# A change to a kernel

A Trainium2 kernel in raw Bass. Each change is traced through the code before it is run; then its result is given, and at the end why.

## The inputs

From the reference program:

~~~python
D_MODEL = 1024
BATCH = 1
SEQ = 1024
DEPTH = 1
DEC_BATCH = 1
DEC_SEQ = 64
PAST_LEN = 128
CHUNK = 64
HEAD_DIM = 64
MIX_WIDTH = D_MODEL
W_A = MIX_WIDTH // 2
W_B = MIX_WIDTH - W_A
H_A = W_A // HEAD_DIM
H_B = W_B // HEAD_DIM
N_PREV_CHUNKS = 8
BAND_CHUNKS = N_PREV_CHUNKS + 1
BAND_PAST = N_PREV_CHUNKS * CHUNK
REL_CLIP = 128
N_REL = 2 * REL_CLIP + 1
Q_BLOCK = 128
N_GROUPS = 4
EXPERTS_PER_GROUP = 8
N_EXPERTS = N_GROUPS * EXPERTS_PER_GROUP
TOP_K_IN_GROUP = 2
D_EXPERT = D_MODEL // 4
IN_COLS = 3 * W_A + H_A + 3 * W_B
SPLITS = (W_A, 2 * W_A, 3 * W_A, 3 * W_A + H_A, 3 * W_A + H_A + W_B, 3 * W_A + H_A + 2 * W_B)
N_MOD = 6
RMS_EPS = 1e-6
ATTN_SCALE = HEAD_DIM ** -0.5
FORGET_BIAS_INIT = 3.0
kernel_name = 'hymba_fox_chunkband_hmoe_stream_step'
~~~

## The kernel

This version passes the check below. Parts that the changes do not touch are left out, as marked.

~~~python
from contextlib import ExitStack
import concourse.bass as bass
from concourse import mybir
F32 = mybir.dt.float32
F32R = mybir.dt.float32r
I32 = mybir.dt.int32
ALU = mybir.AluOpType
ACT = mybir.ActivationFunctionType
AX = mybir.AxisListType
P = 128
D = 1024
NC = D // P
SEQ, DEC, PAST = 1024, 64, 128
NT = SEQ // P
TOK = SEQ + DEC
HD = 64
PAIRS = 4
UNITS = 2 * (NT + 1)
KEYS = SEQ + PAST + DEC
BAND_TILES = 5
BAND = BAND_TILES * P
NG, EPG, NE = 4, 8, 32
NR = NG + NE
DE = 256
# ... lines 25 to 38 stand in the diff
SCALE = HD ** -0.5
EPS = 1e-6
NEG = -1e30 / SCALE
FAR = 1 << 20
BIG = 1e38
V_C, V_BADA, V_NMIX, V_ONORM, V_NFFN, V_END = 0, 16, 64, 72, 80, 88
K_ID, K_ONES = 0, P
K_PRIG = 2 * P
K_PRIE = K_PRIG + NG
K_BASE = K_PRIE + NE
# ... lines 49 to 57 stand in the diff
SH1, SC1, G1, SH2, SC2, G2 = range(6)
HALVES = 12
GROUP = 32
# ... lines 61 to 67 left out
def rows_of(t):
    return DEC if isinstance(t, int) and t == NT else P
# ... lines 70 to 76 left out
def rep(ap, dim, n):
    a = ap.unsqueeze(dim)
    shape = list(a.shape)
    shape[dim] = n
    return a.to_broadcast(shape)
class Scope:
# ... lines 83 to 85 left out
    def sb(self, name, shape, dt=F32):
        return self.ctx.enter_context(self.nc.sbuf_tensor(f"{self.name}_{name}_sb", shape, dt))
    def ps(self, name, shape, dt=F32):
        return self.ctx.enter_context(self.nc.psum_tensor(f"{self.name}_{name}_ps", shape, dt))
    def sem(self, name):
        self.sems.append(self.ctx.enter_context(self.nc.semaphore(f"{self.name}_{name}_sem")))
        return self.sems[-1]
class Own:
    def __init__(self, eng, sem, base=0):
        self.eng, self.sem, self.base, self.n = eng, sem, base, 0
    def __call__(self, ins, wait=True):
        ins.then_inc(self.sem, 1)
        self.n += 1
        if wait:
            self.eng.wait_ge(self.sem, self.base + self.n)
def build(nc, a, o):
    with ExitStack() as ctx:
        keep = Scope(nc, ctx, "keep")
        consts = keep.sb("consts", [P, K_END])
# ... lines 105 to 110 left out
        k = dict(
            waited=waited,
            consts=consts, vecs=vecs, mod=mod, rows_all=rows_all,
            w_out_ld=keep.sem("w_out_ld"), gates_ld=keep.sem("gates_ld"),
            forget=nc.dram_tensor("forget_bias", (8, KEYS), F32, kind="Internal").ap(),
            h2=nc.dram_tensor("h2_rows", (TOK, D), F32, kind="Internal").ap(),
            lists=nc.dram_tensor("lists", (LISTS, 4), I32, kind="Internal").ap(),
# ... lines 118 to 122 left out
        def place(name, at, shape, dt=F32):
# ... lines 124 to 146 left out
                attention(nc, Scope(nc, c, "att"), a, o, k, hT, w_split)
        with ExitStack() as c:
# ... lines 149 to 157 stand in the diff
                return nc.alloc_sbuf_tensor_at(name, shape, dt, offset=late + FLOAT * at)
            k["a_gu"] = place_late("a_gu", 0, [P, SLOTS, NC, 2 * DE])
            k["b_gu"][0] = place_late("b_gu0", SLOTS * GU, [P, NC, 2 * DE])
            k["first_rows"] = place_late("first_rows", 0, [P, SLOTS * GU // D, D])
            k["mix_oT"] = [[place_late(f"mix_oT_{n}{j}", GU + (2 * m + j) * D, [P, NC, P], F32R) for j in range(2)]
# ... lines 163 to 173 left out
def modulation_rows(pe, w, sc, out):
    parts = P // GROUP
    for kc in range(NC):
        first = GROUP * (kc % parts)
        ins = pe.matmul(out[first:first + GROUP, :], sc[:, kc, :], w[:, kc, :], start=(kc < parts), stop=(kc >= NC - parts))
    return ins
def modulate_in(nc, s, a, o, k, hT, w_split):
    consts, vecs, mod, wide = k["consts"], k["vecs"], k["mod"], k["wide"]
    h_hi, h_lo = hT
    TILES = NT + 1
# ... lines 184 to 222 left out
    def _(sp):
# ... lines 224 to 229 left out
        sp.dma_start(consts[:, :], a["consts"][:, 0:K_END]).then_inc(c_ld, 16)
# ... lines 231 to 247 left out
        entries = k["lists"].rearrange("(p n) c -> p (n c)", p=P)
        sp.dma_start(entries[:, 0:D], far).then_inc(k["far_stored"], 16)
        sp.dma_start(entries[:, D:LISTS // P * 4], far[:, 0:LISTS // P * 4 - D]).then_inc(k["far_stored"], 16)
# ... lines 251 to 397 left out
        own = Own(dve, own_dve)
# ... lines 399 to 462 left out
    first = n % PAIRS * P + (512 if banded(n) else 0)
# ... lines 464 to 467 left out
    first = max(0, t - BAND_TILES + 1) if band else 0
# ... lines 469 to 472 left out
TILES = NT + 1
# ... lines 474 to 479 left out
def attention(nc, s, a, o, k, hT, w_parts):
    consts, rows_all, vecs, mod = k["consts"], k["rows_all"], k["vecs"], k["mod"]
# ... lines 482 to 535 left out
        s.sem(n) for n in ("gates_stored", "wo_ld", "wo_upper", "wo_split", "wo_stored"))
    o_ready, oT_out, back_ready, rden_done, o_out = (
        s.sem(n) for n in ("o_ready", "oT_out", "back_ready", "rden_done", "o_out"))
# ... lines 539 to 541 left out
        blocks = len(keys[n][at])
# ... lines 543 to 550 left out
        first = SEQ - prompt.shape[0]
        begin, end = max(lo, first), min(hi, SEQ)
        cols = slice(n % PAIRS * P, n % PAIRS * P + P)
# ... lines 554 to 563 left out
        for at in range(TILES):
# ... lines 565 to 579 left out
        return at, rows_of(at), kb, sum(b[1] for b in kb), TILES * n + at
# ... lines 581 to 596 left out
        def group(n):
            return "b" if banded(n) else "a"
# ... lines 599 to 672 left out
        for sem in k["past"]:
# ... lines 674 to 767 left out
        own = Own(pool, norm_own)
# ... lines 769 to 955 left out
        last = None
# ... lines 957 to 1104 left out
    def _(act):
# ... lines 1106 to 1125 left out
        def exp(n, at, h):
            t, r, kb, wide, u = tile(n, at)
            act.wait_ge(max_done, 2 * u + h + 1)
            act.activation(probs[h][0:r, 0:wide], probs[h][0:r, 0:wide], ACT.Exp,
                           bias=nmax[0:r, 2 * at + h:2 * at + h + 1], scale=-1.0,
                           accum_out=denom[0:r, 2 * at + h:2 * at + h + 1]).then_inc(exp_done, 1)
        def columns_out(n, at):
            t, r, _, _, u = tile(n, at)
            act.wait_ge(o_ready, u + 1)
            act.activation(oT[:, 0:r], o_ps[:, 0:r], ACT.Copy).then_inc(oT_out, 1)
# ... lines 1136 to 1148 left out
        def head_squares(n, at):
            t, r, _, _, u = tile(n, at)
# ... lines 1151 to 1157 left out
            first = pair_columns(n).start
            for h in range(2):
                ins = act.activation(squares[0:r, h, :], rows_all[0:r, t, first + HD * h:first + HD * h + HD], ACT.Square,
                                     accum_out=head_ms[0:r, n % 2, 2 * at + h:2 * at + h + 1])
            ins.then_inc(head_sums, 1)
        own = Own(act, own_act)
        def magnitudes():
            own(act.activation(e_rows[0], z, ACT.Abs), wait=False)
            own(act.activation(e_rows[1], z_end, ACT.Abs))
        def log_terms():
            own(act.activation(e_rows[0], e_rows[0], ACT.Exp, scale=-1.0), wait=False)
# ... lines 1169 to 1171 left out
        def late_out(n):
            act.wait_ge(k["mrow_ready"], n + 1)
            act.wait_ge(k["mod_ready"], n - 1)
            act.activation(mod_rows[n % 2], late_row_ps[n % 2], ACT.Copy).then_inc(k["mrow_out"], 1)
# ... lines 1176 to 1185 left out
        last = None
        for n in range(ALL):
            for at in range(TILES):
# ... lines 1189 to 1201 left out
                last = n, at
        rows_out(*last)
        head_squares(*last)
def mix_out(nc, s, a, o, k):
    consts, rows_all, route = k["consts"], k["rows_all"], k["route"]
    waited = k["waited"]
    ident = consts[:, K_ID:K_ID + P]
    ones = consts[:, K_ONES:K_ONES + P]
    w_hi, w_lo = k["w_out_home"]
    g1, sh2, a2 = k["gate_home"]
    w_r = s.sb("w_r", [P, NC, NR])
    b_r = s.sb("b_r", [P, NR])
    earlier = s.sb("earlier", [P, P])
    half = s.sb("minus_half", [P, 1])
    oT_hi, oT_lo = k["mix_oT"]
    y, h2, x = k["mix_rows"]
    h2T = k["mix_h2T"]
    ms, rstd = s.sb("ms", [P, 1]), s.sb("rstd", [P, 1])
    lg = s.sb("lg", [P, 2, NR])
    gmax = s.sb("gmax", [P, 2])
    dg, eg, pri_g, pen = (s.sb(n, [P, 2, NG]) for n in ("dg", "eg", "pri_g", "pen"))
    gsum, best_g, best_e = (s.sb(n, [P, 2]) for n in ("gsum", "best_g", "best_e"))
    em, em2, pri_e, picked = (s.sb(n, [P, 2, NE]) for n in ("em", "em2", "pri_e", "picked"))
    top = s.sb("top", [P, 2, 8])
    oh = s.sb("oh", [P, 2, 2, NE])
    dv, ev, den = (s.sb(n, [P, 2]) for n in ("dv", "ev", "den"))
    before = s.sb("before", [P, NE])
    slot = s.sb("slot", [P, 2, NE])
# ... lines 1230 to 1240 stand in the diff
    lg_ps, pos_ps = s.ps("lg", [P, 2, 256]), s.ps("pos", [P, 512])
    ld, zeroed, half_set, x_ld = s.sem("ld"), s.sem("zeroed"), s.sem("half_set"), s.sem("x_ld")
    oT_ready, oT_upper, oT_out = s.sem("oT_ready"), s.sem("oT_upper"), s.sem("oT_out")
    y_ready, y_used = s.sem("y_ready"), s.sem("y_used")
    x1_done, xsq_done, ms_done, rstd_done = (s.sem(n) for n in ("x1_done", "xsq_done", "ms_done", "rstd_done"))
    scaled_h2, h2_ready = s.sem("scaled_h2"), s.sem("h2_ready")
    h2_stored = s.sem("h2_stored")
    h2T_ready, h2T_out, lg_ready, lg_used = s.sem("h2T_ready"), s.sem("h2T_out"), s.sem("lg_ready"), s.sem("lg_used")
# ... lines 1249 to 1262 stand in the diff
    def _(sp):
        def load_x(t):
# ... lines 1265 to 1268 left out
        load_x(0)
        sp.dma_start(w_r[:, :, :], a["w_r"]).then_inc(ld, 16)
# ... lines 1271 to 1276 stand in the diff
            r = rows_of(t)
            if t + 1 < TILES:
                load_x(t + 1)
            else:
# ... lines 1281 to 1286 stand in the diff
    @block.gpsimd
    def _(pool):
        pool.memset(half[:, :], -0.5).then_inc(half_set, 1)
        pool.memset(entry[:, :, :, :], 0).then_inc(zeroed, 1)
        pool.memset(before[:, :], 0.0).then_inc(zeroed, 1)
# ... lines 1292 to 1298 stand in the diff
                                        entry[0:r, j, pick, :], None, bounds_check=LISTS - 1, oob_is_err=False)\
                    .then_inc(listed, 16)
        for t in range(TILES):
            r = rows_of(t)
            if not late(t):
                pool.wait_ge(x_ld, 16 * (t + 1))
# ... lines 1305 to 1307 left out
            pool.tensor_tensor(rstd[0:r, :], ms[0:r, :], half[0:r, :], ALU.pow).then_inc(rstd_done, 1)
# ... lines 1309 to 1319 stand in the diff
            r = rows_of(t)
            if t:
                pe.wait_ge(oT_out, t)
            for c in range(NC):
                ins = pe.transpose(oT_ps[:, c, 0:r], rows_all[0:r, t, c * P:(c + 1) * P], ident[0:r, 0:r])
            ins.then_inc(oT_ready, 1)
        def project(t, n):
            r, j = rows_of(t), t % 2
            cols = slice(512 * n, 512 * n + 512)
# ... lines 1329 to 1338 left out
        def transpose_h(t):
            r = rows_of(t)
            pe.wait_ge(h2_ready, t + 1)
            if t:
                pe.wait_ge(h2T_out, t)
            for c in range(NC):
# ... lines 1345 to 1374 stand in the diff
        pe.wait_ge(k["w_out_ld"], 32)
        for t in range(TILES):
# ... lines 1377 to 1384 left out
            if t >= 2:
                route(t - 2)
# ... lines 1387 to 1397 stand in the diff
            lane = slice(BLOCK * m, BLOCK * m + BLOCK)
            pe.matmul(h2T_ps[lane, 0, 0:LOOK], cols[:, m:m + 1].to_broadcast([P, BLOCK]), ident[:, 0:LOOK],
                      start=True, stop=True)
        for m in range(2):
            pe.matmul(y_ps[0:1, m * LOOK:(m + 1) * LOOK], cols[:, 2 + m:3 + m], ident[:, 0:LOOK], start=True, stop=True)
# ... lines 1403 to 1405 left out
    def _(act):
        def upper(t):
# ... lines 1408 to 1411 left out
            act.activation(oT_hi[j][:, :, 0:r], oT_ps[:, :, 0:r], ACT.Copy).then_inc(oT_upper, 1)
        def columns(t):
            r = rows_of(t)
            act.wait_ge(h2T_ready, t + 1)
            if t:
# ... lines 1417 to 1431 stand in the diff
            if t:
                act.wait_ge(rstd_done, t)
            act.activation(y[0:r, :], rows_all[0:r, t, :], ACT.Square, accum_out=ms[0:r, :]).then_inc(xsq_done, 1)
        upper(0)
# ... lines 1436 to 1447 stand in the diff
        own = Own(dve, own_dve)
        def lower(t):
            r, j = rows_of(t), t % 2
            dve.wait_ge(oT_upper, t + 1)
            dve.tensor_tensor(oT_lo[j][:, :, 0:r], oT_ps[:, :, 0:r], oT_hi[j][:, :, 0:r], ALU.subtract).then_inc(oT_out, 1)
# ... lines 1453 to 1463 left out
        def mean_square(t):
            r = rows_of(t)
            dve.wait_ge(xsq_done, t + 1)
            dve.tensor_scalar(ms[0:r, :], ms[0:r, :], 1.0 / D, EPS, ALU.mult, ALU.add).then_inc(ms_done, 1)
        def scale_h2(t):
            r = rows_of(t)
            dve.wait_ge(rstd_done, t + 1)
            if t:
                dve.wait_ge(h2_stored, 16 * t)
                dve.wait_ge(h2T_ready, t)
            dve.scalar_tensor_tensor(h2[0:r, :], rows_all[0:r, t, :], rstd[0:r, 0:1], a2[0:r, cond_of(t), :],
                                     ALU.mult, ALU.mult).then_inc(scaled_h2, 1)
            if late(t):
# ... lines 1477 to 1542 stand in the diff
        for t in range(TILES):
            if t + 1 < TILES:
# ... lines 1545 to 1581 stand in the diff
        own(dve.tensor_scalar(over[:, :], at[:, :], float(NE), -float(NE), ALU.is_ge, ALU.mult))
        own(dve.tensor_tensor(passed[:, :], place[:, :], passed[:, :], ALU.subtract), wait=False)
        own(dve.tensor_tensor(at[:, :], at[:, :], over[:, :], ALU.add))
        own(dve.scalar_tensor_tensor(passed[:, :], at[:, :], float(REGION // BLOCK), passed[:, :], ALU.mult, ALU.add))
        own(dve.tensor_scalar(cols[:, 0:2], passed[:, :], float(BLOCK), float(DUMMY), ALU.mult, ALU.min), wait=False)
        own(dve.tensor_scalar(cols[:, 2:4], at[:, :], float(NE - 1), None, ALU.min), wait=False)
        own(dve.tensor_scalar(half_i[:, :], steps[:, :], 1.0, None, ALU.add))
# ... lines 1589 to 1595 stand in the diff
    consts, waited, route = k["consts"], k["waited"], k["route"]
    table, nb, some, ended, done, steps, cols = (route[n] for n in ("table", "nb", "some", "ended", "done", "steps", "cols"))
    at, x, y = route["at"], k["x"], k["y"]
# ... lines 1599 to 1605 stand in the diff
    rank, first, held = (s.sb(n, [P, 2 * NE]) for n in ("rank", "first", "held"))
    ahead_i = s.sb("ahead_i", [P, 1], I32)
# ... lines 1608 to 1612 left out
    y_ps = s.ps("y", [P, D])
    TILES = NT + 1
    rows_all = k["rows_all"]
    ya, norm, g2 = k["first_rows"][:, 0:TILES, :], k["first_rows"][:, TILES, :], k["first_rows"][:, TILES + 1:TILES + 3, :]
# ... lines 1617 to 1629 stand in the diff
        s.sem(n) for n in ("gu_ready", "gate_done", "hidden_done", "hT_ready", "hT_out"))
# ... lines 1631 to 1634 left out
        s.sem(n) for n in ("summed", "gated", "x_done", "sq_done", "ms_done", "rstd_done", "out_ready"))
# ... lines 1636 to 1650 left out
    def following(eng, p, n, do):
        if p // 2 < SURE:
            do()
        elif p < STEPS:
            with eng.If(n > p // 2):
                do()
            with eng.Else():
                eng.nop()
    def weights(eng, ex, gu, dn, gu_sem, dn_sem):
        if gu is not None:
            eng.dma_start(gu, a["w_gu"][bass.ds(ex, 1)].rearrange("a p k n -> p (a k) n")).then_inc(gu_sem, 16)
        if dn is not None:
            eng.dma_start(dn, a["w_dn"][bass.ds(ex, 1)].rearrange("a p k n -> p (a k) n")).then_inc(dn_sem, 16)
    @block.sync
    def _(sp):
        def load(m):
# ... lines 1667 to 1669 left out
        def landed(m):
            sp.wait_ge(slot_ld[m % SLOTS], 32 * (m // SLOTS + 1))
            sp.sem_inc(loaded, 1)
        def where(m, body):
            with sp.If(loads > m):
                body(m)
            with sp.Else():
                sp.nop()
        def follow(m):
            last = look(sp, T_FREE, m - SLOTS, 1, STEPS)
            alone(sp, y_ready, last, waited)
            load(m)
# ... lines 1682 to 1690 stand in the diff
            if m + SLOTS < NE:
                where(m + SLOTS, follow)
        n = look(sp, T_ROUNDS, 0, 1, ROUNDS)
        alone(sp, gu_ready, 2 * n, waited)
        sp.dma_start(norm, rep(a["norm_final"], 0, P)).then_inc(norm_ld, 16)
# ... lines 1696 to 1699 left out
        alone(sp, scattered[0], 16 * n, waited)
        alone(sp, scattered[1], 16 * n, waited)
        for t in range(TILES):
            r = rows_of(t)
            sp.dma_start(ya[0:r, t, :], k["yrows"][t * P:t * P + r, :]).then_inc(back[t], 16)
            sp.dma_start(yb[0:r, t, :], k["yrows"][t * P + TOK:t * P + TOK + r, :]).then_inc(back[t], 16)
# ... lines 1706 to 1712 left out
    def _(pool):
        def listing(p):
            pool.indirect_dma_start(entry[:, p, :], None, k["lists"], bass.IndirectOffsetOnAxis(ap=at[:, p:p + 1], axis=0),
                                    bounds_check=LISTS - 1, oob_is_err=False).then_inc(listed[p % 4], 16)
        def gather(p):
# ... lines 1718 to 1729 stand in the diff
        pool.memset(half[:, :], -0.5).then_inc(half_set, 1)
# ... lines 1731 to 1737 left out
        def body(p, n):
# ... lines 1739 to 1741 left out
            pool.indirect_dma_start(k["yrows"], bass.IndirectOffsetOnAxis(ap=entry[:, p, 1:2], axis=0), y[p % 2][:, :], None,
                                    bounds_check=2 * TOK - 1, oob_is_err=False).then_inc(scattered[p % 2], 16)
# ... lines 1744 to 1746 left out
        for t in range(TILES):
            r = rows_of(t)
            pool.wait_ge(sq_done, t + 1)
            pool.tensor_scalar(ms[0:r, t:t + 1], ms[0:r, t:t + 1], 1.0 / D, EPS, ALU.mult, ALU.add).then_inc(ms_done, 1)
# ... lines 1751 to 1753 left out
    def _(pe):
        def transpose_x(p):
            pe.wait_ge(gathered[p % 3], 16 * (p // 3 + 1))
# ... lines 1757 to 1759 left out
        def gate_up(p):
            slot = look(pe, T_SLOT, p, 0, SLOTS - 1)
            need = look(pe, T_NEED, p, 1, NE)
            alone(pe, loaded, need, waited)
            pe.wait_ge(gu_ld[p % 3], 16 * (p // 3 + 1))
# ... lines 1765 to 1778 left out
        def down(p):
            slot = look(pe, T_SLOT, p, 0, SLOTS - 1)
            pe.wait_ge(dn_ld[p % 2], 16 * (p // 2 + 1))
# ... lines 1782 to 1834 left out
    def _(act):
        def expert(p):
            return look(act, T_EXPERT, p, 0, NE - 1)
        def load_gu(p, ex):
            weights(act, ex, b_gu[p % 3][:, :, :], None, gu_ld[p % 3], None)
        def load_dn(p, ex):
            weights(act, ex, None, b_dn[p % 2][:, :, :], None, dn_ld[p % 2])
        def move_xT(p):
            act.wait_ge(xT_ready, p + 1)
            act.activation(xT[:, 0:4, :], xT_ps[:, 0:4, :], ACT.Copy).then_inc(xT_out_act, 1)
        def silu(p):
            act.wait_ge(gu_ready, p + 1)
# ... lines 1847 to 1858 stand in the diff
            following(act, p + 3, n, lambda: load_gu(p + 3, expert(p + 3)))
            following(act, p + 2, n, lambda: move_xT(p + 2))
# ... lines 1861 to 1865 left out
            if p >= 2:
                act.wait_ge(scattered[p % 2], 16 * (p // 2))
# ... lines 1868 to 1871 left out
        for t in range(TILES):
# ... lines 1873 to 1875 left out
            act.activation(squares[0:r, :], ya[0:r, t, :], ACT.Square, accum_out=ms[0:r, t:t + 1]).then_inc(sq_done, 1)
# ... lines 1877 to 1890 stand in the diff
        own(dve.tensor_scalar(ahead_i[:, :], count[:, :], 86.0, None, ALU.mult))
        own(dve.tensor_scalar(ahead_i[:, :], ahead_i[:, :], 8, None, ALU.logical_shift_right))
        own(dve.tensor_copy(over[:, :], ahead_i[:, :]))
        own(dve.scalar_tensor_tensor(cols[:, 0:1], over[:, :], -float(SLOTS), count[:, :], ALU.mult, ALU.add))
        own(dve.tensor_scalar(held[:, :], rank[:, :], index, None, ALU.is_le))
# ... lines 1896 to 1902 left out
        dve.tensor_tensor(cols[:, 3:4], count[:, :], steps[:, :], ALU.min).then_inc(cols_done, 1)
        dve.wait_ge(table_ready, 1)
        dve.tensor_copy(table[:, T_SLOT:T_ROUNDS], y_ps[0:1, 0:4 * LOOK + 1]).then_inc(table_set, 1)
# ... lines 1906 to 1914 left out
        def body(p, n):
# ... lines 1916 to 1923 left out
            if p >= 2:
                dve.wait_ge(scattered[p % 2], 16 * (p // 2))
# ... lines 1926 to 1947 left out
def constants():
    import numpy as np
    c = np.zeros((P, K_ALL), np.float32)
    i, j = np.arange(P)[:, None], np.arange(P)[None, :]
    c[:, K_ID:K_ID + P] = i == j
    c[:, K_OWN:K_OWN + P] = np.where(j <= i, 0.0, NEG)
    c[:, K_BEFORE:K_BEFORE + P] = i < j
# ... lines 1955 to 1968 stand in the diff
    import concourse.bacc as bacc
    from concourse.bass_utils import run_bass_kernel_spmd
    x = {name: np.asarray(v) for name, v in inputs.items()}
# ... lines 1972 to 2023 left out
~~~

## The check

Each version is built for the chip and then run in the instruction-level simulator with its race detector on. The run must end, and the outputs must be finite and agree with the reference within bounds. A version can fail by a data race, a semaphore race, a deadlock, NaN or inf, wrong values, a read of memory that it has not written, or a refusal by the build. The simulator fills memory that was never written with NaN and refuses most reads of bytes that still belong to an earlier tile.

## Change 1, to the kernel above

~~~diff
--- before.py
+++ after.py
@@ -25,14 +25,15 @@
 BLOCK = 64
 NBLK = (2 * TOK + NE * (BLOCK - 1)) // BLOCK
 ROUNDS = (NBLK + 3) // 4
-REGION = TOK
+REGION = TOK + BLOCK
+ENTRIES = 2 * NE + 2
 DUMMY = NE * REGION
 LISTS = DUMMY + P
 SLOTS = 3
 STEPS = 2 * ROUNDS
 SURE = (2 * TOK // P + 1) // 2
 LOOK = STEPS
-A_FIRST, B_FIRST = 0, NE - 1
+A_FIRST, A_SECOND, B_FIRST, B_SECOND = 0, 1, NE - 1, NE - 2
 T_FIRST, T_EXPERT, T_SLOT, T_NEED, T_HELD, T_FREE = (LOOK * n for n in range(6))
 T_LOADS, T_ROUNDS = 6 * LOOK, 6 * LOOK + 1
 TABLE = 6 * LOOK + 2
@@ -49,9 +50,11 @@
 K_TOK = K_BASE + NE
 K_SUM = K_TOK + 4
 K_FOLD = K_SUM + 2
-K_SOME = K_FOLD + 1
+K_SOME = K_FOLD + LOOK
 K_ORDER = K_SOME + NE
-K_HEADS = K_ORDER + NE
+K_ROUND = K_ORDER + NE
+K_AT = K_ROUND + NE
+K_HEADS = K_AT + 1
 K_END = K_HEADS + 8
 K_OWN, K_BEFORE = K_END, K_END + P
 K_ALL = K_END + 2 * P
@@ -149,9 +152,11 @@
             route = Scope(nc, c, "route")
             k["route"] = dict(
                 table=route.sb("table", [1, TABLE], I32), at=route.sb("at", [P, LOOK], I32),
-                nb=route.sb("nb", [P, 2, NE]), some=route.sb("some", [P, 2 * NE]), ended=route.sb("ended", [P, 2 * NE]),
-                done=route.sb("done", [P, 2, 2 * NE]), steps=route.sb("steps", [P, 1]), cols=route.sb("cols", [P, 8]))
+                nb=route.sb("nb", [P, ENTRIES]), some=route.sb("some", [P, 2 * NE]), ended=route.sb("ended", [P, ENTRIES]),
+                done=route.sb("done", [P, 2, ENTRIES]), entries=route.sb("entries", [P, LOOK, 4], I32), steps=route.sb("steps", [P, 1]), cols=route.sb("cols", [P, 8]))
             k["first_ld"] = [route.sem(f"first_ld_{n}") for n in ("a", "b_gu", "b_dn")]
+            k["second_ld"] = [route.sem(f"second_ld_{n}") for n in ("a", "b_gu", "b_dn")]
+            k["first_listed"], k["first_gathered"] = route.sem("first_listed"), route.sem("first_gathered")
             late = nc.sbuf_base
             route.sb("late", [P, (SLOTS + 1) * GU])
             def place_late(name, at, shape, dt=F32):
@@ -1230,11 +1235,12 @@
     junk = s.sb("junk", [P, 2, NE])
     slot_f = s.sb("slot_f", [P, 2, 2])
     slot_i = s.sb("slot_i", [P, 2, 2], I32)
-    tok = s.sb("tok", [P, 2, 2, 2])
+    tok = s.sb("tok", [P, 2, 2])
+    first_at = s.sb("first_at", [P, 1], I32)
     entry = s.sb("entry", [P, 2, 2, 4], I32)
     table, nb, some, ended, done, steps, cols = (route[n] for n in ("table", "nb", "some", "ended", "done", "steps", "cols"))
     nb_i, half_i = s.sb("nb_i", [P, NE], I32), s.sb("half_i", [P, 1], I32)
-    beyond, spare = s.sb("beyond", [P, 1]), s.sb("spare", [P, 2, 2 * NE])
+    beyond, spare = s.sb("beyond", [P, 1]), s.sb("spare", [P, 2, ENTRIES])
     place, at, passed, over = (s.sb(n, [P, 2]) for n in ("place", "at", "passed", "over"))
     oT_ps, h2T_ps = s.ps("oT", [P, NC, P]), s.ps("h2T", [P, NC, P])
     y_ps = s.ps("y", [P, D])
@@ -1249,14 +1255,13 @@
     dg_done, eg_done, dv_done, ev_done = s.sem("dg_done"), s.sem("eg_done"), s.sem("dv_done"), s.sem("ev_done")
     picked_done, pos_ready, slots_done, listed = (s.sem(n) for n in ("picked_done", "pos_ready", "slots_done", "listed"))
     cols_done, table_ready = s.sem("cols_done"), s.sem("table_ready")
+    x_zeroed, first_at_set = s.sem("x_zeroed"), s.sem("first_at_set")
     own_dve, g_own = s.sem("own_dve"), s.sem("g_own")
     xp, xs = a["x_prompt"][0], a["x_sample"][0]
     block = s.ctx.enter_context(nc.Block())
-    GROUPS = [(t,) for t in range(NT - 1)] + [(NT - 1, NT)]
-    def ends(t):
-        return t is not None and t >= 0 and any(g[-1] == t for g in GROUPS)
-    def group(t):
-        return next((n, g) for n, g in enumerate(GROUPS) if t in g)
+    last_pos_ps = oT_ps[:, 0, 0:2 * NE]
+    def positions_of(t):
+        return last_pos_ps[:, 0:NE] if t == NT else pos_ps[:, 0:NE]
     def late(t):
         return t == NT
     @block.sync
@@ -1271,6 +1276,7 @@
         sp.dma_start(b_r[:, :], rep(a["b_r"], 0, P)).then_inc(ld, 16)
         sp.dma_start(earlier[:, :], a["consts"][:, K_BEFORE:K_BEFORE + P]).then_inc(ld, 16)
         a_ld, b_gu_ld, b_dn_ld = k["first_ld"]
+        a2_ld, b2_gu_ld, b2_dn_ld = k["second_ld"]
         sp.dma_start(k["a_gu"][:, 0, :, :], a["w_gu"][A_FIRST]).then_inc(a_ld, 16)
         sp.dma_start(k["b_gu"][0][:, :, :], a["w_gu"][B_FIRST]).then_inc(b_gu_ld, 16)
         for t in range(TILES):
@@ -1281,6 +1287,10 @@
                 sp.wait_ge(y_ready, TILES)
                 sp.dma_start(k["a_dn"][:, 0, :, :], a["w_dn"][A_FIRST]).then_inc(a_ld, 16)
                 sp.dma_start(k["b_dn"][0][:, :, :], a["w_dn"][B_FIRST]).then_inc(b_dn_ld, 16)
+                sp.dma_start(k["b_gu"][1][:, :, :], a["w_gu"][B_SECOND]).then_inc(b2_gu_ld, 16)
+                sp.dma_start(k["b_dn"][1][:, :, :], a["w_dn"][B_SECOND]).then_inc(b2_dn_ld, 16)
+                sp.dma_start(k["a_gu"][:, 1, :, :], a["w_gu"][A_SECOND]).then_inc(a2_ld, 16)
+                sp.dma_start(k["a_dn"][:, 1, :, :], a["w_dn"][A_SECOND]).then_inc(a2_ld, 16)
             sp.wait_ge(h2_ready, t + 1)
             sp.dma_start(k["h2"][t * P:t * P + r, :], h2[0:r, :]).then_inc(h2_stored, 16)
         sp.wait_ge(h2_stored, 16 * TILES)
@@ -1292,7 +1302,7 @@
         pool.memset(lg[:, :, :], 0.0).then_inc(zeroed, 1)
         pool.wait_ge(half_set, 1)
         def scatter(t):
-            r, j = rows_of(t), group(t)[1].index(t)
+            r, j = rows_of(t), t % 2
             alone(pool, slots_done, t + 1, waited)
             for pick in range(2):
                 pool.indirect_dma_start(k["lists"], bass.IndirectOffsetOnAxis(ap=slot_i[0:r, j, pick:pick + 1], axis=0),
@@ -1309,11 +1319,19 @@
             if not late(t):
                 pool.wait_ge(scaled_h2, t + 1)
                 pool.tensor_tensor(h2[0:r, :], h2[0:r, :], sh2[0:r, cond_of(t), :], ALU.add).then_inc(h2_ready, 1)
-            if ends(t - 2):
+            if t >= 2:
                 scatter(t - 2)
-        for t in GROUPS[-1]:
+        for t in (NT - 1, NT):
             scatter(t)
         pool.wait_ge(listed, 32 * TILES)
+        pool.wait_ge(first_at_set, 1)
+        pool.indirect_dma_start(route["entries"][:, 0, :], None, k["lists"], bass.IndirectOffsetOnAxis(ap=first_at[:, 0:1], axis=0),
+                                bounds_check=LISTS - 1, oob_is_err=False).then_inc(k["first_listed"], 16)
+        pool.wait_ge(k["first_listed"], 16)
+        pool.wait_ge(x_zeroed, 3)
+        pool.wait_ge(h2_stored, 16 * TILES)
+        pool.indirect_dma_start(k["x"][0][:, :], None, k["h2"], bass.IndirectOffsetOnAxis(ap=route["entries"][:, 0, 0:1], axis=0),
+                                bounds_check=TOK - 1, oob_is_err=False).then_inc(k["first_gathered"], 16)
     @block.tensor
     def _(pe):
         def transpose_o(t):
@@ -1345,30 +1363,24 @@
                 ins = pe.transpose(h2T_ps[:, c, 0:r], h2[0:r, c * P:(c + 1) * P], ident[0:r, 0:r])
             ins.then_inc(h2T_ready, 1)
         def route(t):
-            r, (_, g) = rows_of(t), group(t)
+            r = rows_of(t)
             pe.wait_ge(h2T_out, t + 1)
-            if g[0]:
-                pe.wait_ge(lg_used, g[0])
+            if t:
+                pe.wait_ge(lg_used, t)
             for c in range(NC):
-                ins = pe.matmul(lg_ps[0:r, g.index(t), 0:NR], h2T[:, c, 0:r], w_r[:, c, :], start=(c == 0), stop=(c == NC - 1))
+                ins = pe.matmul(lg_ps[0:r, 0, 0:NR], h2T[:, c, 0:r], w_r[:, c, :], start=(c == 0), stop=(c == NC - 1))
             ins.then_inc(lg_ready, 1)
         def positions(t):
-            n, g = group(t)
-            pe.wait_ge(picked_done, n + 1)
-            if g[0]:
-                pe.wait_ge(slots_done, g[0])
-            for j, u in enumerate(g):
-                r = rows_of(u)
-                out = pos_ps[0:r, NE * j:NE * j + NE]
-                pe.matmul(out, earlier[0:r, 0:r], picked[0:r, j, :], start=True, stop=False)
-                for i in range(j):
-                    pe.matmul(out, ones[:, 0:r], picked[:, i, :], start=False, stop=False)
-                ins = pe.matmul(out, ones[:, 0:r], before[:, :], start=False, stop=True)
-            if g[-1] == NT:
-                total = pos_ps[:, 2 * NE:3 * NE]
-                for j, u in enumerate(g):
-                    r = rows_of(u)
-                    pe.matmul(total, ones[0:r, :], picked[0:r, j, :], start=(j == 0), stop=False)
+            r, own_picks = rows_of(t), picked[0:rows_of(t), t % 2, :]
+            pe.wait_ge(picked_done, t + 1)
+            if t and t != NT:
+                pe.wait_ge(slots_done, t)
+            out = positions_of(t)[0:r, :]
+            pe.matmul(out, earlier[0:r, 0:r], own_picks, start=True, stop=False)
+            ins = pe.matmul(out, ones[:, 0:r], before[:, :], start=False, stop=True)
+            if t == NT:
+                total = last_pos_ps[:, NE:2 * NE]
+                pe.matmul(total, ones[0:r, :], own_picks, start=True, stop=False)
                 ins = pe.matmul(total, ones, before[:, :], start=False, stop=True)
             ins.then_inc(pos_ready, 1)
         transpose_o(0)
@@ -1387,11 +1399,12 @@
             project(t, 1)
             if t:
                 transpose_h(t - 1)
-            if ends(t - 2):
+            if t >= 2:
                 positions(t - 2)
         route(NT - 1)
         transpose_h(NT)
         route(NT)
+        positions(NT - 1)
         positions(NT)
         pe.wait_ge(cols_done, 1)
         for m in range(2):
@@ -1417,15 +1430,16 @@
                 act.wait_ge(lg_ready, t)
             act.activation(h2T[:, :, 0:r], h2T_ps[:, :, 0:r], ACT.Copy).then_inc(h2T_out, 1)
         def exps(t):
-            n, g = group(t)
-            act.wait_ge(dg_done, n + 1)
-            r = rows_of(g[0])
-            for j in range(len(g)):
-                ins = act.activation(eg[0:r, j, :], dg[0:r, j, :], ACT.Exp, accum_out=gsum[0:r, j:j + 1])
-            ins.then_inc(eg_done, 1)
-            act.wait_ge(dv_done, n + 1)
-            ins = act.activation(ev[0:r, 0:len(g)], dv[0:r, 0:len(g)], ACT.Exp)
-            ins.then_inc(ev_done, 1)
+            r, j = rows_of(t), t % 2
+            act.wait_ge(dg_done, t + 1)
+            act.activation(eg[0:r, j, :], dg[0:r, j, :], ACT.Exp, accum_out=gsum[0:r, j:j + 1]).then_inc(eg_done, 1)
+            act.wait_ge(dv_done, t + 1)
+            act.activation(ev[0:r, j:j + 1], dv[0:r, j:j + 1], ACT.Exp).then_inc(ev_done, 1)
+        def clear_x():
+            act.wait_ge(h2_ready, TILES)
+            for j in range(3):
+                act.activation(k["x"][j][:, :].rearrange("p (m n) -> p m n", n=P), rep(ones, 1, D // P), ACT.Copy, scale=0.0)\
+                   .then_inc(x_zeroed, 1)
         def square(t):
             r = rows_of(t)
             act.wait_ge(x1_done, t + 1)
@@ -1436,12 +1450,14 @@
         for t in range(TILES):
             if t + 1 < TILES:
                 upper(t + 1)
-            if ends(t - 2):
+            if t >= 2:
                 exps(t - 2)
             if t:
                 columns(t - 1)
             square(t)
         columns(NT)
+        clear_x()
+        exps(NT - 1)
         exps(NT)
     @block.vector
     def _(dve):
@@ -1477,66 +1493,59 @@
                 dve.wait_ge(scaled_h2, t + 1)
                 dve.tensor_tensor(h2[0:r, :], h2[0:r, :], sh2[0:r, cond_of(t), :], ALU.add).then_inc(h2_ready, 1)
         def choose(t):
-            n, g = group(t)
-            r, w = rows_of(g[0]), len(g)
+            r, j = rows_of(t), t % 2
             dve.wait_ge(lg_ready, t + 1)
-            for j, u in enumerate(g):
-                v = rows_of(u)
-                dve.tensor_tensor(lg[0:v, j, :], lg_ps[0:v, j, 0:NR], b_r[0:v, :], ALU.add).then_inc(lg_used, 1)
+            dve.tensor_tensor(lg[0:r, j, :], lg_ps[0:r, 0, 0:NR], b_r[0:r, :], ALU.add).then_inc(lg_used, 1)
             dve.wait_ge(lg_used, t + 1)
-            groups, best, gains = lg[0:r, 0:w, 0:NG], pri_g[0:r, 0:w, :], dg[0:r, 0:w, :]
-            own(dve.tensor_reduce(gmax[0:r, 0:w], groups, AX.X, ALU.max))
-            dve.tensor_tensor(gains, groups, rep(gmax[0:r, 0:w], 2, NG), ALU.subtract).then_inc(dg_done, 1)
-            dve.wait_ge(dg_done, n + 1)
-            own(dve.scalar_tensor_tensor(best, gains, 0.0, rep(consts[0:r, K_PRIG:K_PRIG + NG], 1, w), ALU.is_equal, ALU.mult))
-            own(dve.tensor_reduce(best_g[0:r, 0:w], best, AX.X, ALU.max))
-            own(dve.tensor_tensor(pen[0:r, 0:w, :], best, rep(best_g[0:r, 0:w], 2, NG), ALU.is_equal))
-            own(dve.tensor_scalar(pen[0:r, 0:w, :], pen[0:r, 0:w, :], 2e30, -1e30, ALU.mult, ALU.add))
-            own(dve.tensor_tensor(em[0:r, 0:w, :].rearrange("p t (g e) -> p t g e", g=NG),
-                                  lg[0:r, 0:w, NG:NR].rearrange("p t (g e) -> p t g e", g=NG),
-                                  rep(pen[0:r, 0:w, :], 3, EPG), ALU.min), wait=False)
+            groups, best, gains = lg[0:r, j, 0:NG], pri_g[0:r, j, :], dg[0:r, j, :]
+            own(dve.tensor_reduce(gmax[0:r, j:j + 1], groups, AX.X, ALU.max))
+            dve.tensor_tensor(gains, groups, gmax[0:r, j:j + 1].to_broadcast([r, NG]), ALU.subtract).then_inc(dg_done, 1)
+            dve.wait_ge(dg_done, t + 1)
+            own(dve.scalar_tensor_tensor(best, gains, 0.0, consts[0:r, K_PRIG:K_PRIG + NG], ALU.is_equal, ALU.mult))
+            own(dve.tensor_reduce(best_g[0:r, j:j + 1], best, AX.X, ALU.max))
+            own(dve.tensor_tensor(pen[0:r, j, :], best, best_g[0:r, j:j + 1].to_broadcast([r, NG]), ALU.is_equal))
+            own(dve.tensor_scalar(pen[0:r, j, :], pen[0:r, j, :], 2e30, -1e30, ALU.mult, ALU.add))
+            own(dve.tensor_tensor(em[0:r, j, :].rearrange("p (g e) -> p g e", g=NG),
+                                  lg[0:r, j, NG:NR].rearrange("p (g e) -> p g e", g=NG),
+                                  rep(pen[0:r, j, :], 2, EPG), ALU.min), wait=False)
             alone(dve, own_dve, own.n, waited)
-            for j in range(w):
-                own(dve.max(top[0:r, j, :], em[0:r, j, :]), wait=(j == w - 1))
-            dve.tensor_tensor(dv[0:r, 0:w], top[0:r, 0:w, 1], top[0:r, 0:w, 0], ALU.subtract).then_inc(dv_done, 1)
-            src, pri = em[0:r, 0:w, :], pri_e[0:r, 0:w, :]
+            own(dve.max(top[0:r, j, :], em[0:r, j, :]))
+            dve.tensor_tensor(dv[0:r, j:j + 1], top[0:r, j, 1:2], top[0:r, j, 0:1], ALU.subtract).then_inc(dv_done, 1)
+            src, pri = em[0:r, j, :], pri_e[0:r, j, :]
             for m in range(2):
-                own(dve.tensor_tensor(pri, src, rep(top[0:r, 0:w, m], 2, NE), ALU.is_equal))
-                own(dve.tensor_tensor(pri, pri, rep(consts[0:r, K_PRIE:K_PRIE + NE], 1, w), ALU.mult))
-                own(dve.tensor_reduce(best_e[0:r, 0:w], pri, AX.X, ALU.max))
-                own(dve.tensor_tensor(oh[0:r, m, 0:w, :], pri, rep(best_e[0:r, 0:w], 2, NE), ALU.is_equal))
+                own(dve.tensor_tensor(pri, src, top[0:r, j, m:m + 1].to_broadcast([r, NE]), ALU.is_equal))
+                own(dve.tensor_tensor(pri, pri, consts[0:r, K_PRIE:K_PRIE + NE], ALU.mult))
+                own(dve.tensor_reduce(best_e[0:r, j:j + 1], pri, AX.X, ALU.max))
+                own(dve.tensor_tensor(oh[0:r, m, j, :], pri, best_e[0:r, j:j + 1].to_broadcast([r, NE]), ALU.is_equal))
                 if m == 0:
-                    own(dve.scalar_tensor_tensor(em2[0:r, 0:w, :], oh[0:r, 0, 0:w, :], -3e38, em[0:r, 0:w, :],
-                                                 ALU.mult, ALU.add))
-                    src = em2[0:r, 0:w, :]
-            dve.tensor_tensor(picked[0:r, 0:w, :], oh[0:r, 0, 0:w, :], oh[0:r, 1, 0:w, :], ALU.add).then_inc(picked_done, 1)
+                    own(dve.scalar_tensor_tensor(em2[0:r, j, :], oh[0:r, 0, j, :], -3e38, em[0:r, j, :], ALU.mult, ALU.add))
+                    src = em2[0:r, j, :]
+            if t:
+                dve.wait_ge(pos_ready, t)
+                own(dve.tensor_tensor(before[:, :], before[:, :], picked[:, 1 - j, :], ALU.add), wait=False)
+            dve.tensor_tensor(picked[0:r, j, :], oh[0:r, 0, j, :], oh[0:r, 1, j, :], ALU.add).then_inc(picked_done, 1)
         def enter(t):
-            n, g = group(t)
-            r, w = rows_of(g[0]), len(g)
-            if g[0]:
-                dve.wait_ge(listed, 32 * g[0])
-            dve.wait_ge(eg_done, n + 1)
-            dve.wait_ge(ev_done, n + 1)
-            weight = entry[0:r, 0:w, :, 2].bitcast(F32)
-            own(dve.scalar_tensor_tensor(den[0:r, 0:w], ev[0:r, 0:w], 1.0, gsum[0:r, 0:w], ALU.add, ALU.mult))
-            own(dve.reciprocal(weight[:, :, 0], den[0:r, 0:w]))
-            dve.tensor_tensor(weight[:, :, 1], weight[:, :, 0], ev[0:r, 0:w], ALU.mult)
-            own(dve.tensor_copy(entry[0:r, 0:w, :, 0:2], tok[0:r, 0:w, :, :]))
+            r, j = rows_of(t), t % 2
+            if t >= 2:
+                dve.wait_ge(listed, 32 * (t - 1))
+            dve.wait_ge(eg_done, t + 1)
+            dve.wait_ge(ev_done, t + 1)
+            weight = entry[0:r, j, :, 2].bitcast(F32)
+            own(dve.scalar_tensor_tensor(den[0:r, j:j + 1], ev[0:r, j:j + 1], 1.0, gsum[0:r, j:j + 1], ALU.add, ALU.mult))
+            own(dve.reciprocal(weight[:, 0:1], den[0:r, j:j + 1]))
+            dve.tensor_tensor(weight[:, 1:2], weight[:, 0:1], ev[0:r, j:j + 1], ALU.mult)
+            own(dve.tensor_copy(entry[0:r, j, :, 0:2], tok[0:r, :, :]))
             if t != NT:
-                own(dve.tensor_scalar(tok[:, :, :, :], tok[:, :, :, :], float(P), None, ALU.add), wait=False)
-            dve.wait_ge(pos_ready, n + 1)
-            for j, u in enumerate(g):
-                v = rows_of(u)
-                own(dve.tensor_tensor(slot[0:v, j, :], pos_ps[0:v, NE * j:NE * j + NE], consts[0:v, K_BASE:K_BASE + NE], ALU.add))
-                for m in range(2):
-                    own(dve.tensor_tensor_reduce(junk[0:v, m, :], slot[0:v, j, :], oh[0:v, m, j, :], 1.0, 0.0, ALU.mult, ALU.add,
-                                                 slot_f[0:v, j, m:m + 1]), wait=(m == 1))
-                if t != NT:
-                    own(dve.tensor_tensor(before[:, :], before[:, :], picked[:, j, :], ALU.add))
-                dve.tensor_copy(slot_i[0:v, j, :], slot_f[0:v, j, :]).then_inc(slots_done, 1)
-        for j in range(2):
-            own(dve.tensor_scalar(tok[:, j, :, :], consts[:, K_TOK:K_TOK + 4].rearrange("p (a b) -> p a b", a=2),
-                                  float(P * j), None, ALU.add))
+                own(dve.tensor_scalar(tok[:, :, :], tok[:, :, :], float(P), None, ALU.add), wait=False)
+            dve.wait_ge(pos_ready, t + 1)
+            own(dve.tensor_tensor(slot[0:r, j, :], positions_of(t)[0:r, :], consts[0:r, K_BASE:K_BASE + NE], ALU.add))
+            for m in range(2):
+                own(dve.tensor_tensor_reduce(junk[0:r, m, :], slot[0:r, j, :], oh[0:r, m, j, :], 1.0, 0.0, ALU.mult, ALU.add,
+                                             slot_f[0:r, j, m:m + 1]), wait=(m == 1))
+            dve.tensor_copy(slot_i[0:r, j, :], slot_f[0:r, j, :]).then_inc(slots_done, 1)
+        own(dve.tensor_copy(tok[:, :, :], consts[:, K_TOK:K_TOK + 4].rearrange("p (a b) -> p a b", a=2)))
+        dve.tensor_copy(first_at[:, :], consts[:, K_AT:K_AT + 1]).then_inc(first_at_set, 1)
+        own(dve.tensor_copy(nb[:, 2 * NE:ENTRIES], ones[:, 0:ENTRIES - 2 * NE]))
         lower(0)
         dve.wait_ge(zeroed, 3)
         dve.wait_ge(k["gates_ld"], 96)
@@ -1545,37 +1554,40 @@
                 lower(t + 1)
             if t == 2:
                 dve.wait_ge(ld, 48)
-            if ends(t - 2):
+            if t >= 2:
                 choose(t - 2)
             gated(t)
-            if ends(t - 2):
+            if t >= 2:
                 enter(t - 2)
             mean_square(t)
             scale_h2(t)
+        choose(NT - 1)
         choose(NT)
+        enter(NT - 1)
         enter(NT)
         index = consts[:, K_TOK:K_TOK + 1]
         own = Own(dve, g_own)
-        cnt = pos_ps[:, 2 * NE:3 * NE]
-        one = ones[:, 0:2 * NE]
-        own(dve.tensor_tensor(nb[:, 0, :], cnt, consts[:, K_SOME:K_SOME + NE], ALU.max))
-        own(dve.tensor_scalar(nb_i[:, :], nb[:, 0, :], float(BLOCK - 1), None, ALU.add))
+        cnt = last_pos_ps[:, NE:2 * NE]
+        one = ones[:, 0:ENTRIES]
+        several, single = nb[:, 0:NE], nb[:, NE:2 * NE]
+        own(dve.tensor_tensor(several, cnt, consts[:, K_SOME:K_SOME + NE], ALU.max))
+        own(dve.tensor_tensor(nb_i[:, :], several, consts[:, K_ROUND:K_ROUND + NE], ALU.add))
         own(dve.tensor_scalar(nb_i[:, :], nb_i[:, :], 6, None, ALU.logical_shift_right))
-        own(dve.tensor_copy(nb[:, 1, :], nb_i[:, :]))
-        own(dve.tensor_tensor(nb[:, 0, :], nb[:, 1, :], consts[:, K_ORDER:K_ORDER + NE], ALU.add))
-        own(dve.scalar_tensor_tensor(nb[:, 0, :], nb[:, 0, :], 1.0, nb[:, 1, :], ALU.is_gt, ALU.mult))
-        own(dve.tensor_tensor(nb[:, 1, :], nb[:, 1, :], nb[:, 0, :], ALU.subtract))
-        blocks = nb[:, :, :].rearrange("p a n -> p (a n)")
+        own(dve.tensor_copy(single, nb_i[:, :]))
+        own(dve.tensor_tensor(several, single, consts[:, K_ORDER:K_ORDER + NE], ALU.add))
+        own(dve.scalar_tensor_tensor(several, several, 1.0, single, ALU.is_gt, ALU.mult))
+        own(dve.tensor_tensor(single, single, several, ALU.subtract))
+        blocks, total = nb[:, :], ended[:, ENTRIES - 1:ENTRIES]
         own(dve.tensor_tensor_scan(ended[:, :], one, blocks, 0.0, ALU.mult, ALU.add))
-        own(dve.tensor_scalar(half_i[:, :], ended[:, 2 * NE - 1:2 * NE], 1.0, None, ALU.add))
+        own(dve.tensor_scalar(half_i[:, :], total, 1.0, None, ALU.add))
         own(dve.tensor_scalar(half_i[:, :], half_i[:, :], 1, None, ALU.logical_shift_right))
         own(dve.tensor_copy(steps[:, :], half_i[:, :]))
         own(dve.tensor_scalar(beyond[:, :], index, steps[:, 0:1], float(P), ALU.is_ge, ALU.mult))
-        own(dve.tensor_scalar(at[:, 0:1], index, -1.0, ended[:, 2 * NE - 1:2 * NE], ALU.mult, ALU.add))
+        own(dve.tensor_scalar(at[:, 0:1], index, -1.0, total, ALU.mult, ALU.add))
         own(dve.tensor_tensor(place[:, 0:1], index, beyond[:, :], ALU.add), wait=False)
         own(dve.tensor_scalar(over[:, 0:1], at[:, 0:1], steps[:, 0:1], 2.0 * P, ALU.is_le, ALU.mult))
         own(dve.scalar_tensor_tensor(place[:, 1:2], at[:, 0:1], -1.0, over[:, 0:1], ALU.add, ALU.add))
-        own(dve.tensor_tensor(done[:, :, :], rep(ended[:, :], 1, 2), rep(place[:, :], 2, 2 * NE), ALU.is_le))
+        own(dve.tensor_tensor(done[:, :, :], rep(ended[:, :], 1, 2), rep(place[:, :], 2, ENTRIES), ALU.is_le))
         own(dve.tensor_tensor(spare[:, :, :], done[:, :, :], rep(blocks, 1, 2), ALU.mult), wait=False)
         own(dve.tensor_reduce(at[:, :], done[:, :, :], AX.X, ALU.add))
         own(dve.tensor_reduce(passed[:, :], spare[:, :, :], AX.X, ALU.add), wait=False)
@@ -1589,7 +1601,7 @@
         own(dve.tensor_scalar(half_i[:, :], half_i[:, :], 1, None, ALU.logical_shift_right))
         dve.tensor_copy(cols[:, 4:5], half_i[:, :]).then_inc(cols_done, 1)
         dve.wait_ge(table_ready, 1)
-        own(dve.tensor_scalar(route["at"][:, :], h2T_ps[:, 0, 0:LOOK], consts[:, K_FOLD:K_FOLD + 1], None, ALU.add), wait=False)
+        own(dve.tensor_tensor(route["at"][:, :], h2T_ps[:, 0, 0:LOOK], consts[:, K_FOLD:K_FOLD + LOOK], ALU.add), wait=False)
         own(dve.tensor_copy(table[:, 0:T_SLOT], y_ps[0:1, 0:T_SLOT]), wait=False)
         own(dve.tensor_copy(table[:, T_ROUNDS:TABLE], y_ps[0:1, T_ROUNDS:TABLE]))
 def experts(nc, s, a, o, k):
@@ -1599,7 +1611,7 @@
     ident = consts[:, K_ID:K_ID + P]
     index = consts[:, K_TOK:K_TOK + 1]
     a_gu, a_dn, b_gu, b_dn = k["a_gu"], k["a_dn"], k["b_gu"], k["b_dn"]
-    entry = s.sb("entries", [P, LOOK, 4], I32)
+    entry = route["entries"]
     xT = s.sb("xT", [P, NC, P])
     gate = s.sb("gate", [P, DE])
     hT = s.sb("hT", [P, 2, P])
@@ -1617,13 +1629,13 @@
     yb, squares = k["second"][:, 0:TILES, :], k["second"][:, TILES, :]
     ms, rstd, half = s.sb("ms", [P, TILES]), s.sb("rstd", [P, TILES]), s.sb("minus_half", [P, 1])
     sum_ps = [xT_ps[:, :, :].rearrange("p c n -> p (c n)"), gu_all_ps[:, :, :].rearrange("p c n -> p (c n)"), y_ps[:, :]]
-    listed = [s.sem(f"listed{j}") for j in range(4)]
-    gathered, scattered = [s.sem(f"gathered{j}") for j in range(3)], [s.sem(f"scattered{j}") for j in range(2)]
+    listed = [k["first_listed"]] + [s.sem(f"listed{j}") for j in range(1, 4)]
+    gathered, scattered = [k["first_gathered"]] + [s.sem(f"gathered{j}") for j in (1, 2)], [s.sem(f"scattered{j}") for j in range(2)]
     first_a, first_b_gu, first_b_dn = k["first_ld"]
-    gu_ld = [first_b_gu] + [s.sem(f"gu_ld{j}") for j in (1, 2)]
-    dn_ld = [first_b_dn, s.sem("dn_ld1")]
-    slot_ld = [first_a] + [s.sem(f"slot_ld{n}") for n in range(1, SLOTS)]
-    x_zeroed = s.sem("x_zeroed")
+    second_a, second_b_gu, second_b_dn = k["second_ld"]
+    gu_ld = [first_b_gu, second_b_gu, s.sem("gu_ld2")]
+    dn_ld = [first_b_dn, second_b_dn]
+    slot_ld = [first_a, second_a] + [s.sem(f"slot_ld{n}") for n in range(2, SLOTS)]
     own_dve, cols_done, table_ready, table_set = s.sem("own_dve"), s.sem("cols_done"), s.sem("table_ready"), s.sem("table_set")
     loaded, xT_ready, xT_out_act, xT_out_dve = (s.sem(n) for n in ("loaded", "xT_ready", "xT_out_act", "xT_out_dve"))
     gu_ready, gate_done, hidden_done, hT_ready, hT_out = (
@@ -1682,9 +1694,7 @@
         sp.wait_ge(table_set, 1)
         loads = look(sp, T_LOADS, 0, 1, NE)
         landed(0)
-        sp.wait_ge(gu_ld[1], 16)
-        where(1, load)
-        sp.wait_ge(dn_ld[1], 16)
+        sp.wait_ge(gu_ld[2], 16)
         where(2, load)
         for m in range(NE - 1):
             where(m + 1, landed)
@@ -1718,12 +1728,9 @@
             pool.wait_ge(listed[p % 4], 16 * (p // 4 + 1))
             pool.indirect_dma_start(x[p % 3][:, :], None, k["h2"], bass.IndirectOffsetOnAxis(ap=entry[:, p, 0:1], axis=0),
                                     bounds_check=TOK - 1, oob_is_err=False).then_inc(gathered[p % 3], 16)
-        for p in range(3):
+        for p in (1, 2):
             listing(p)
-        for j in range(3):
-            pool.memset(x[j][:, :], 0.0).then_inc(x_zeroed, 1)
-        pool.wait_ge(x_zeroed, 3)
-        for p in range(3):
+        for p in (1, 2):
             gather(p)
         for p in range(3, 6):
             listing(p)
@@ -1847,12 +1854,11 @@
             if p:
                 act.wait_ge(hT_ready, p)
             act.activation(gate[:, :], gu_ps[p % 2][:, 0:DE], ACT.Silu).then_inc(gate_done, 1)
-        held = {p: expert(p) for p in (1, 2)}
-        load_gu(1, held[1])
-        load_dn(1, held[1])
+        held = expert(2)
+        act.wait_ge(gathered[0], 16)
+        load_gu(2, held)
         move_xT(0)
         n = look(act, T_ROUNDS, 0, 1, ROUNDS)
-        following(act, 2, n, lambda: load_gu(2, held[2]))
         silu(0)
         move_xT(1)
         def body(p, n):
@@ -1877,14 +1883,14 @@
     @block.vector
     def _(dve):
         own = Own(dve, own_dve)
-        blocks = nb[:, :, :].rearrange("p a n -> p (a n)")
+        blocks = nb[:, 0:2 * NE]
         one = consts[:, K_ONES:K_ONES + 2 * NE]
         own(dve.tensor_scalar(some[:, :], blocks, 0.0, None, ALU.is_gt))
-        own(dve.tensor_tensor(first[:, :], ended[:, :], blocks, ALU.subtract), wait=False)
+        own(dve.tensor_tensor(first[:, :], ended[:, 0:2 * NE], blocks, ALU.subtract), wait=False)
         own(dve.tensor_tensor_scan(rank[:, :], one, some[:, :], 0.0, ALU.mult, ALU.add))
         own(dve.scalar_tensor_tensor(first[:, :], first[:, :], steps[:, 0:1], some[:, :], ALU.is_lt, ALU.mult))
         own(dve.tensor_reduce(cols[:, 4:5], first[:, :], AX.X, ALU.add), wait=False)
-        own(dve.tensor_tensor(held[:, :], done[:, 0, :], some[:, :], ALU.mult))
+        own(dve.tensor_tensor(held[:, :], done[:, 0, 0:2 * NE], some[:, :], ALU.mult))
         own(dve.tensor_reduce(count[:, :], held[:, :], AX.X, ALU.add))
         own(dve.scalar_tensor_tensor(cols[:, 1:2], count[:, :], 1.0, cols[:, 4:5], ALU.add, ALU.min))
         own(dve.tensor_scalar(count[:, :], cols[:, 1:2], -1.0, None, ALU.add))
@@ -1955,14 +1961,18 @@
     c[:, K_ONES:K_ONES + P] = 1.0
     c[:, K_PRIG:K_PRIG + NG] = NG - np.arange(NG)
     c[:, K_PRIE:K_PRIE + NE] = NE - np.arange(NE)
-    c[:, K_BASE:K_BASE + NE] = REGION * np.arange(NE)
+    last = np.arange(NE) >= B_SECOND
+    c[:, K_BASE:K_BASE + NE] = REGION * np.arange(NE) - BLOCK * last
     c[:, K_TOK:K_TOK + 4] = np.arange(P)[:, None] + np.array([0, 0, 0, TOK])
     c[:, K_SUM:K_SUM + 2] = i % GROUP == np.arange(2)
-    c[:, K_FOLD:K_FOLD + 1] = i % BLOCK
+    c[:, K_FOLD:K_FOLD + LOOK] = i % BLOCK
+    c[BLOCK:P, K_FOLD + 1] += REGION * B_SECOND - BLOCK - DUMMY
+    c[:, K_AT:K_AT + 1] = i % BLOCK + (i >= BLOCK) * (REGION * B_FIRST - BLOCK)
     c[:, K_HEADS:K_HEADS + 8] = i % 8 == np.arange(8)
-    ends = np.isin(np.arange(NE), (A_FIRST, B_FIRST))
-    c[:, K_SOME:K_SOME + NE] = ends
-    c[:, K_ORDER:K_ORDER + NE] = np.where(np.arange(NE) == A_FIRST, NBLK, np.where(np.arange(NE) == B_FIRST, -NBLK, 0))
+    ends = np.isin(np.arange(NE), (A_FIRST, A_SECOND))
+    c[:, K_SOME:K_SOME + NE] = ends | last
+    c[:, K_ORDER:K_ORDER + NE] = np.where(ends, NBLK, 0)
+    c[:, K_ROUND:K_ROUND + NE] = np.where(last, -1, BLOCK - 1)
     return c
 def kernel(**inputs):
     import numpy as np
~~~

### Trace

1. Hunks in order.
- Constants: REGION 1088 to 1152, ENTRIES=66, A_SECOND, B_SECOND. K_FOLD has LOOK columns; K_ROUND and K_AT are new.
- Route scope: nb, ended and done widened, `entries` moved in, `second_ld`, `first_listed` and `first_gathered` added.
- mix_out buffers: tok narrowed, `first_at` added; semaphores `x_zeroed` and `first_at_set`; `last_pos_ps` over oT_ps; groups dropped.
- SP: four more weight loads after `y_ready`.
- Pool: scatter per tile with j = t % 2; then the first listing and gather.
- PE: route, positions and totals per tile.
- ACT: exps per tile, and `clear_x`.
- DVE: choose and enter per tile, and block counts with two extra entries.
- experts: p = 0 listing and gather, weights p = 1 and slot 1 now come preloaded; memsets gone.
- constants(): new bases.

2. Address arithmetic. LISTS = 32*1152 + 128 = 36992, and 36992/128*4 = 1156 columns, so the second fill writes 132 columns from `far`. REGION // BLOCK = 18 exactly. For n >= 30 the base is 1152n - 64. Expert 29 ends by 1152*29 + 1088 = 1152*30 - 64, where expert 30 begins. Expert 30 ends by 1152*31 - 128, below expert 31's start. No regions overlap.

3. Do the two extra entries point at the right lists? The last block has at = 65, and 65 - 32 = 33; the second last gives 64 - 32 = 32. Both addresses are clamped to DUMMY. Column 1 of K_FOLD adds `REGION * B_SECOND - BLOCK - DUMMY` for the upper half, giving 1152*30 - 64 plus i % 64. Column 0 is replaced by K_AT, whose upper half is 1152*31 - 64. The table names expert 31 for p = 1, since min(32, 31) = 31, but `load_gu(1, ...)` and `load_dn(1, ...)` are gone and b_gu[1], b_dn[1] hold B_SECOND. That name is not used for a load.

4. Block counts. For experts 30 and 31, (max(cnt,1) - 1) >> 6 is the ceiling less one, and the extra ones restore it. Experts 0 and 1 have at least one block and order NBLK, so they lead the "several" part; slot 1 is expert 1. At most four zeros are raised to one: (2176 + 4 + 2016)/64 gives 65 blocks, still within 17 rounds.

5. PSUM. `last_pos_ps` lies in oT_ps. Position matmuls for NT wait for `picked_done` NT+1, which DVE raises after lower(NT), itself after upper(NT). The oT readers have therefore finished. The output group closes before `total` starts. Its `start=True` clears bits, not data (the Trainium skill, PSUM page), so the positions survive.

6. `before`. choose(t) waits `pos_ready` t, then adds picked[1-j], then writes picked[j] with `picked_done`. positions(t-1) has read the old value. At t = NT, `before` holds tiles 0 to 7 and `total` adds tile 8. The add has `wait=False`, but the later picked write on DVE's strict FIFO carries the increment PE waits for. In PSUM, positions(t) waits `slots_done` t, so the reader of t-1 is done; NT uses the other tensor.

7. Tail order, asked as a deadlock. PE route(NT) waits `lg_used` 8, which choose(7) gives without needing exps. ACT columns(8) then lets route(8) go. positions(7) needs `picked_done` 8 and `slots_done` 7, from enter(6) in the loop. choose(8) waits `pos_ready` 8, which positions(7) gives. exps(7) and exps(8) follow clear_x, and enter(7), enter(8) wait for them. No cycle appears.

8. `entry` and `slot_i` by parity. enter(t) rewrites entry[:, j] after

`if t >= 2: dve.wait_ge(listed, 32 * (t - 1))`

Each scatter(t) issues two indirect DMAs, each `.then_inc(listed, 16)`, all on the one semaphore `listed`. enter(2) waits 32 and means scatter(0). Which scatters can already be in flight?
- DVE at loop trip 3 runs enter(1), raising `slots_done` to 2.
- Pool at its trip 3 ends with scatter(1), whose wait is `alone(pool, slots_done, t + 1, waited)` with value 2.
- DVE goes on to mean_square(3), scale_h2(3), choose(2), and only then enter(2) at trip 4.
So scatter(1) may be issued before enter(2) waits, with 64 increments outstanding in all and a wait for 32.

9. Does something order scatter(0) before scatter(1) lands? enter(1) has t < 2 and no `listed` wait. Pool's printed waits in the loop are `x_ld`, `scaled_h2`, `slots_done`; lines 1305 to 1307 are left out, but they lead to the pow on ms, and `listed` has no evident role there. Pool waits for `listed` in print only at the end, `32 * TILES`. For a middle trip, enter(5) waits 128 (tiles 0 to 3), while scatter(4) needs only `slots_done` 5 from enter(4), and enter(4) waited only 96. Tiles 3 and 4 are both in flight, with up to 160.

10. Could queue order save it? Both scatters leave from Pool. The DMA page of the Trainium skill says that two in-flight DMAs sharing one semaphore let a wait pass early, as the later DMA's early engine completions fill the count, and asks for one semaphore per slot. It also says that nothing orders DMAs across the 16 engines. So 32 can be met partly by scatter(1), while scatter(0) still reads entry[:, 0] and slot_i[:, 0], which enter(2) overwrites.

11. Against the old code: it waited `32 * g[0]`, the total of every scatter issued before, so no later increment could meet it. The experts part, with the same two-deep pattern, uses `scattered[p % 2]` and `listed[p % 4]`. The new wait is the one that leaves a later tile outstanding.

12. New loads. a_gu slot 1 covers mix_oT (offset GU, four D-sized pieces = GU). SP waits `y_ready` TILES first, after which PE has read mix_oT. The homes of b_gu[1], b_dn[1], a_dn and k["x"] are left out, so their overlaps stay undecided; clear_x does wait `h2_ready` TILES.

13. Counts in experts. `slot_ld[1]` is awaited at 32 and second_a gets two loads; gu_ld[1] and dn_ld[1] get 16 each. `listed[0]` starts at 16, and p = 4 waits 32; `gathered[0]` starts at 16, and p = 3 waits 32. The first gather follows `x_zeroed` 3, `first_listed` and `h2_stored` total. All are consistent.

14. Space in mix_out grows by 544 bytes for entries plus some small columns; the total cannot be formed.

15. Ranking: the arithmetic, PSUM and tail order hold. The one fault found is the partial wait on `listed`, first reachable at enter(2). Values may still come out right, since the simulated scatters are short, but the wait is satisfiable by different increments. The forecast is a semaphore race; the memory race on entry and slot_i is its consequence and ranks behind it.

Verdict before the run: it fails with a semaphore race (chance of passing: 14 in 100).

### Result

The version failed with a semaphore race.

~~~text
SemaphoreRace: DVE (I-10217) waits for semaphore $234 mix_listed_sem >= 32, which can be met by Pool (I-8989) (incremented it to 16), Pool (I-8992) (incremented it to 32) and also by Pool (I-9004) (incremented it to 48), Pool (I-9007) (incremented it to 64): on hardware the wait may pass after either.
~~~

## Trying a fix

Steps 8 to 10 found it: I-10217 is the wait for 32 in `enter(2)`; I-8989 and I-8992, to 16 and 32, are `scatter(0)`; I-9004 and I-9007, to 48 and 64, are `scatter(1)`. Each parity of `entry` and `slot_i` needs its own semaphore.

~~~diff
--- before.py
+++ after.py
@@ -1254,5 +1254,6 @@
     h2T_ready, h2T_out, lg_ready, lg_used = s.sem("h2T_ready"), s.sem("h2T_out"), s.sem("lg_ready"), s.sem("lg_used")
     dg_done, eg_done, dv_done, ev_done = s.sem("dg_done"), s.sem("eg_done"), s.sem("dv_done"), s.sem("ev_done")
-    picked_done, pos_ready, slots_done, listed = (s.sem(n) for n in ("picked_done", "pos_ready", "slots_done", "listed"))
+    picked_done, pos_ready, slots_done = (s.sem(n) for n in ("picked_done", "pos_ready", "slots_done"))
+    listed = [s.sem(f"listed{j}") for j in range(2)]
     cols_done, table_ready = s.sem("cols_done"), s.sem("table_ready")
     x_zeroed, first_at_set = s.sem("x_zeroed"), s.sem("first_at_set")
@@ -1308,5 +1309,5 @@
                 pool.indirect_dma_start(k["lists"], bass.IndirectOffsetOnAxis(ap=slot_i[0:r, j, pick:pick + 1], axis=0),
                                         entry[0:r, j, pick, :], None, bounds_check=LISTS - 1, oob_is_err=False)\
-                    .then_inc(listed, 16)
+                    .then_inc(listed[j], 16)
         for t in range(TILES):
             r = rows_of(t)
@@ -1324,5 +1325,6 @@
         for t in (NT - 1, NT):
             scatter(t)
-        pool.wait_ge(listed, 32 * TILES)
+        pool.wait_ge(listed[0], 32 * ((TILES + 1) // 2))
+        pool.wait_ge(listed[1], 32 * (TILES // 2))
         pool.wait_ge(first_at_set, 1)
         pool.indirect_dma_start(route["entries"][:, 0, :], None, k["lists"], bass.IndirectOffsetOnAxis(ap=first_at[:, 0:1], axis=0),
@@ -1528,5 +1530,5 @@
             r, j = rows_of(t), t % 2
             if t >= 2:
-                dve.wait_ge(listed, 32 * (t - 1))
+                dve.wait_ge(listed[j], 32 * (t // 2))
             dve.wait_ge(eg_done, t + 1)
             dve.wait_ge(ev_done, t + 1)
~~~

`enter(t)` now waits for exactly the scatters of its own parity up to t-2; `scatter(t)`, the next on that semaphore, needs `slots_done` from `enter(t)`. The final waits are 160 for five even tiles and 128 for four odd ones. One semaphore is added, with no new wait cycle. The main risk is a second fault in the preloads or in `clear_x`, whose buffer homes are left out. Chance of passing: 77 in 100.

The patched version passed the check.

The pass confirms the cause and bears out the forecast's waits of 160 and 128; the patched version was not run on a chip. It cures the fault: the semaphore used by `scatter(t)` gets no further increment before `enter(t)`, and the overlap of scatters of neighbouring tiles stays. It gives up one semaphore. The risk named in the preloads and in `clear_x` did not show, though no run tested those hunks alone.

## Why change 1 failed

The rule that decides the case is stated by the message, and the DMA page of the Trainium skill agrees: two DMAs in flight on one semaphore let early engine completions fill the count. Before the change, `32 * g[0]` was the total of every scatter issued so far, so nothing later was outstanding. After it, the increments of `scatter(1)` are ordered neither after the wait for 32 nor after the increments of `scatter(0)` that this wait counts. On a chip, `enter(2)` could thus overwrite `entry[:, 0]` while scatter(0) still reads it (not run).

The trace in hindsight. The forecast was right, and steps 8 and 10 decided it. Step 9's middle trip recounts correctly: 128 awaited, 160 possible.

Step 1 says "totals per tile", but PE forms `total` only at `t == NT`. Step 11 is false in one detail: "with the same two-deep pattern" covers `listed[p % 4]`, which rotates over four semaphores; only `scattered[p % 2]` is two-deep.

Step 12 rested on left-out lines for what `y_ready` counts, step 9 partly on lines around `rstd`, and step 6 on FIFO order for `before`. Step 15's "simulated scatters are short" was a guess. The patched version keeps the order, PSUM use and loads of steps 5, 7, 12 and 13 and passed the check.

To carry over. When a change relaxes a DMA wait on a shared semaphore to an older total, check whether a later DMA on that semaphore is ordered after the wait, or else after the increments that the wait counts. If it is ordered after neither, add such an order or, as here, count each buffer on its own semaphore.
